# A change to a kernel

A Trainium2 kernel in raw Bass. Each change is traced through the code before it is run; then its result is given, and at the end why.

## The inputs

From the reference program:

~~~python
D_MODEL = 2048
BATCH = 1
SEQ = 256
DEPTH = 1
N_BRANCH = 4
MIX_W = D_MODEL // 4
POOL_GROUPS = 4
POOL_WINDOWS = (2, 4, 8, 16)
POOL_GC = MIX_W // POOL_GROUPS
POOL_OUT = D_MODEL // POOL_GROUPS
CONF_W = MIX_W
CONF_KERNEL = 31
SC_W = MIX_W
SC_KERNEL = 3
FN_GROUPS = 4
FN_GC = MIX_W // FN_GROUPS
OFF_A = 0
OFF_B = OFF_A + MIX_W
OFF_C = OFF_B + 2 * CONF_W
OFF_D = OFF_C + 3 * SC_W
OFF_G = OFF_D + MIX_W
N_IN = OFF_G + N_BRANCH * D_MODEL
N_GROUPS = 4
EXPERTS_PER_GROUP = 8
N_EXPERTS = N_GROUPS * EXPERTS_PER_GROUP
TOP_K = 2
D_EXPERT = D_MODEL // 4
EXPERT_BLOCK = 128
EPS = 1e-6
kernel_name = "hybrid_pool_conformer_shortconv_fnet_hmoe_adaln"
_drawn_inputs = setup_inputs
def setup_inputs(seed: int = 0) -> dict:
    key = jax.random.key(seed)
    ks = iter(jax.random.split(key, 32))
    L, D = DEPTH, D_MODEL
    def nrm(shape, scale):
        return jax.random.normal(next(ks), shape, jnp.float32) * scale
    return {
        "x": nrm((BATCH, SEQ, D), 1.0),
        "c": nrm((BATCH, D), 1.0),
        "ada_w": nrm((L, D, 6 * D), 0.5 * D ** -0.5),
        "ada_b": nrm((L, 6 * D), 0.01),
        "norm1_g": 1.0 + nrm((L, D), 0.02),
        "w_in": nrm((L, D, N_IN), D ** -0.5),
        "pool_w": nrm((L, POOL_GROUPS, POOL_GC, POOL_OUT), POOL_GC ** -0.5),
        "pool_scale": 1.0 + nrm((L, D), 0.02),
        "conf_dw_w": nrm((L, CONF_KERNEL, CONF_W), CONF_KERNEL ** -0.5),
        "conf_dw_b": nrm((L, CONF_W), 0.01),
        "conf_ln_g": 1.0 + nrm((L, CONF_W), 0.02),
        "conf_ln_b": nrm((L, CONF_W), 0.01),
        "conf_w_out": nrm((L, CONF_W, D), CONF_W ** -0.5),
        "sc_conv_w": nrm((L, SC_KERNEL, SC_W), SC_KERNEL ** -0.5),
        "sc_w_out": nrm((L, SC_W, D), SC_W ** -0.5),
        "fnet_w_out": nrm((L, MIX_W, D), MIX_W ** -0.5),
        "w_o": nrm((L, D, D), D ** -0.5),
        "norm2_g": 1.0 + nrm((L, D), 0.02),
        "rg_w": nrm((L, D, N_GROUPS), D ** -0.5),
        "rg_b": nrm((L, N_GROUPS), 0.01),
        "re_w": nrm((L, D, N_EXPERTS), D ** -0.5),
        "re_b": nrm((L, N_EXPERTS), 0.01),
        "exp_w1": nrm((L, N_EXPERTS, D, D_EXPERT), D ** -0.5),
        "exp_w3": nrm((L, N_EXPERTS, D, D_EXPERT), D ** -0.5),
        "exp_w2": nrm((L, N_EXPERTS, D_EXPERT, D), D_EXPERT ** -0.5),
        "final_g": 1.0 + nrm((D,), 0.02),
    }
def setup_inputs(seed=0):
    import zlib
    import numpy as np
    out = dict(_drawn_inputs(seed))
    spreads = {}
    factors = {'pool_scale': 16.62,
     'conf_dw_b': 8.0,
     'conf_ln_g': 21.099,
     'conf_ln_b': 34.809,
     'rg_b': 22.033,
     're_b': 30.777,
     'final_g': 7.459,
     'norm2_g': 4.314}
    for name, (base, spread) in spreads.items():
        noise = np.random.default_rng([zlib.crc32(name.encode()), seed]).standard_normal(out[name].shape)
        drawn = base * np.exp(spread * noise) if base else spread * noise
        out[name] = __import__('jax').numpy.asarray(drawn.astype(out[name].dtype))
    for name, factor in factors.items():
        out[name] = (out[name] * factor).astype(out[name].dtype)
    return out
~~~

## The kernel

This version passes the check below. Parts that the changes do not touch are left out, as marked.

~~~python
from contextlib import ExitStack
import concourse.bass as bass
from concourse import mybir
F32 = mybir.dt.float32
F32R = mybir.dt.float32r
BF16 = mybir.dt.bfloat16
I32 = mybir.dt.int32
ALU = mybir.AluOpType
ACT = mybir.ActivationFunctionType
AX_X = mybir.AxisListType.X
P = 128
D = 2048
S = 256
KT = D // P
TT = S // P
# ... lines 16 to 18 left out
GROUPS, PER_GROUP = 4, 8
NE = GROUPS * PER_GROUP
# ... lines 21 to 23 left out
EPS = 1e-6
# ... lines 25 to 37 left out
NWIN = 64
MAXWIN = S // NWIN
HALF = KT // 2
CHUNKS = 8
PAIRS = S * 2
PADDED = PAIRS + NWIN
MAXPASS = NE + (PAIRS - 1) // (NWIN + 1)
NPT = MAXPASS + 1
C_N1, C_ADA, C_N2 = 0, 16, 112
C_PS, C_DWB, C_LNG, C_LNB, C_SCW = 128, 144, 148, 152, 156
C_DW = 168
C_C = C_DW + CONF_K * MT
N_COL = C_C + KT
SH1, SC1, GT1, SH2, SC2, GT2 = range(6)
# ... lines 52 to 58 stand in the diff
    with ExitStack() as ctx:
        def sb(name, shape, dt=F32):
            return ctx.enter_context(nc.sbuf_tensor(name, shape, dt))
        def sem(name):
            return ctx.enter_context(nc.semaphore(name))
        base = (nc.sbuf_base + 31) // 32 * 32
        ring = sb("ring", [P, N_SLOT, SLOT])
        r_h = sb("r_h", [P, KT * S])
        r_b = sb("r_b", [P, KT * S])
        r_m = sb("r_m", [P, 4096 + 2048 + 2176 + 2048])
        r_c = sb("r_c", [P, N_MIXC])
        keep = sb("keep", [P, N_KEEP])
        col = sb("col", [P, N_COL])
        mod = sb("mod", [P, 6, KT])
        scale1 = sb("scale1", [P, KT])
        scale2 = sb("scale2", [P, KT])
        ccol = col[:, C_C:C_C + KT]
        stat = sb("stat", [P, 32])
# ... lines 77 to 79 left out
        x1 = r_h[:, :].rearrange("p (t d) -> p t d", t=TT)
        brT = r_b[:, :].rearrange("p (b c t) -> p b c t", b=N_BRANCH, c=MT)
        xn2 = r_b[:, :].rearrange("p (t d) -> p t d", t=TT)
# ... lines 83 to 89 stand in the diff
        o = 6144 + MT * (S + CONF_K - 1)
        cxpad = r_m[:, o:o + MT * (S + SC_K - 1)].rearrange("p (c t) -> p c t", c=MT)
        pq = r_m[:, 6144:6144 + 2048].rearrange("p (q n) -> p q n", q=4)
        diag = r_m[:, 8320:8320 + 2048].rearrange("p (c k) -> p c k", c=KT)
        acc = r_m[:, 8320:8320 + 2048]
        iota = r_m[:, 8320:8320 + 512]
        e0 = 9216
        pair_win = r_m[:, 0:256].rearrange("p (t m j) -> p t m j", t=TT, m=2)
        pair_wT = r_m[:, 256:512]
        pass_n = r_m[:, 512:512 + MAXPASS]
        fgrow = r_m[:, 1024:3072]
        gt2row = r_m[:, 6144:7168].rearrange("p (b n) -> p b n", b=2)
        diag2 = r_m[:, 4096:6144].rearrange("p (c k) -> p c k", c=KT)
        selw = r_m[:, 7168:7168 + TT * PADDED].rearrange("p (t j) -> p t j", t=TT)
# ... lines 104 to 110 stand in the diff
        def at(name, shape, dt, offset):
            return nc.alloc_sbuf_tensor_at(name, shape, dt, offset=base + offset)
# ... lines 113 to 126 left out
        xparts = at("xparts", [P, 3, TT, D], BF16, 90112)
        sel = r_c[:, 0:576].bitcast(BF16).rearrange("p (t j) -> p t j", t=TT)
        sel_e = r_c[:, 576:640].bitcast(BF16).rearrange("p (t n) -> p t n", t=TT)
# ... lines 130 to 133 left out
        ident, ones, tri = keep[:, 0:128], keep[:, 128:256], keep[:, 256:384]
        io8 = keep[:, 384:400].rearrange("p (t e) -> p t e", t=TT)
# ... lines 136 to 138 left out
            o = (2 * (part % 2) + v) * PART
            return acc[:, o:o + PART]
# ... lines 141 to 152 stand in the diff
        ec = sb("ec", [32, 16])
        eh = sb("eh", [32, 4, MAXPASS])
        ps = ctx.enter_context(nc.psum_tensor("ps", [P, 8, 512], F32))
        def tiles(b, n=2):
            return ps[:, b:b + n, :].rearrange("p b (h t) -> p (b h) t", t=S)
# ... lines 158 to 198 left out
        inv_ready = sem("inv_ready")
        root_done = sem("root_done")
# ... lines 201 to 203 left out
        x_again = sem("x_again")
        iota_in = sem("iota_in")
# ... lines 206 to 222 stand in the diff
        diag2_ready = sem("diag2_ready")
        gt2_row = sem("gt2_row")
        gt2_saved = sem("gt2_saved")
# ... lines 226 to 233 left out
        sel_ready = sem("sel_ready")
# ... lines 235 to 243 left out
        parts_sub = sem("parts_sub")
        parts_act = sem("parts_act")
        col_done = sem("col_done")
        pass_hot = sem("pass_hot")
        pass_done = sem("pass_done")
        comb_done = sem("comb_done")
        sq_done = sem("sq_done")
# ... lines 251 to 281 left out
        def _(sp):
# ... lines 283 to 369 left out
            for n in range(8):
                if n == 2:
                    sp.wait_ge(g_used, 8 * 16)
                    sp.dma_start(x1, x_v).then_inc(x_again, 16)
                if n == 3:
                    sp.wait_ge(row_done, 2)
                    sp.dma_start(iota, iota_const).then_inc(iota_in, 16)
                    sp.dma_start(rw[:, :, 0:4], rg_w.rearrange("(p k) n -> p k n", p=P)).then_inc(iota_in, 16)
                    sp.dma_start(rw[:, :, 4:36], re_w.rearrange("(p k) n -> p k n", p=P)).then_inc(iota_in, 16)
# ... lines 379 to 399 left out
            sp.wait_ge(y_done, 16)
            for q in range(2):
# ... lines 402 to 410 stand in the diff
            with sp.Fori(1, MAXPASS) as p:
                with sp.If(p < n_pass):
                    before = sp.value_load(etab[0:1, bass.ds(p - 1, 1)], min_val=0, max_val=NE - 1)
                    e = sp.value_load(etab[0:1, bass.ds(p, 1)], min_val=0, max_val=NE - 1)
# ... lines 415 to 426 left out
            for t in range(TT):
                sp.wait_ge(fin_ready, t + 1)
                sp.dma_start(out_v[:, t, :], slot(2)[:, t * D:(t + 1) * D]).then_inc(out_done, 16)
            sp.wait_ge(out_done, 32)
# ... lines 431 to 441 stand in the diff
            pe.wait_ge(const_in, 48)
            for t in range(TT):
                pe.wait_ge(xn_ready, t + 1)
            for b in range(8):
                for k in (2 * b, 2 * b + 1):
                    for t in range(TT):
                        last = nc.tensor.transpose(tiles(b, 1)[:, k % 2, t * P:(t + 1) * P],
# ... lines 449 to 659 left out
            for t in range(TT):
                for n in range(4):
# ... lines 662 to 688 stand in the diff
                    o = 4 * (2 * b + side)
                    last = mm(ps[side * NWIN:(side + 1) * NWIN, 4 + b, :], ones[:, 0:NWIN], diag2[:, o:o + 4, :],
                              start=True, stop=True)
            last.then_inc(gt2_row, 1)
            pe.wait_ge(mask_ready, 1)
            mall = ra[:, :, :, :].rearrange("p t g e -> p t (g e)")
            mm(ps[:, 1, 0:32], tri, mall[:, 0, :], start=True, stop=True)
            mm(ps[:, 1, 32:64], ones, mall[:, 0, :], start=True, stop=False)
            mm(ps[:, 1, 32:64], tri, mall[:, 1, :], start=False, stop=True)
# ... lines 698 to 711 stand in the diff
                    k = half * HALF + kk
                    for t in range(TT):
                        for i in range(3):
                            last = mm(gat[:, kk, :], xparts[:, i, t, k * P:(k + 1) * P], sel_e[:, t, :],
# ... lines 716 to 754 left out
            def first(p, with_second):
                for c in range(4):
                    if c % 2 == 0:
                        pe.wait_ge(xe_ready, 2 * p + c // 2 + 1)
                    for m in range(2):
                        pe.wait_ge(w13_in[2 * c + m], 16 * p + 16)
                    for kk in range(4):
                        k = 4 * c + kk
                        for m in range(2):
                            last = mm(ps[m * NWIN:(m + 1) * NWIN, 2, :], xe[:, k, :],
                                      chunk(2 * c + m)[:, kk * F:(kk + 1) * F],
                                      start=(k == 0), stop=(k == KT - 1))
                    last.then_inc(w13_used, 1)
                    if with_second and c == 0:
                        second(p, 0, 2)
                    if c == 1:
                        pe.wait_ge(sel_ready, p + 2)
                        pe.wait_ge(xe_ready, 2 * p + 2)
                        gather(0)
                        if with_second:
                            second(p, 2, 4)
                    if with_second and c >= 2:
                        for i in range(2):
                            combine(p, 2 * (c - 2) + i)
            pe.sem_inc(w13_used, 4)
# ... lines 780 to 787 stand in the diff
            first(0, False)
            with pe.Fori(1, MAXPASS) as p:
                with pe.If(p < n_pass):
                    pe.wait_ge(xe_ready, 2 * p + 1)
                    gather(1)
                    turn(p)
                    turn_weights(p)
                    first(p, True)
# ... lines 796 to 801 left out
        def _(act):
            A = nc.scalar.activation
# ... lines 804 to 807 left out
            for t in range(TT):
                last = A(r_b[:, t * D:(t + 1) * D], x_in[:, t, :], ACT.Square, accum_out=stat[:, t:t + 1])
                last.then_inc(sq_done, 1)
            act.wait_ge(inv_ready, 1)
            A(stat[:, 2:4], stat[:, 2:4], ACT.Sqrt).then_inc(root_done, 1)
            act.wait_ge(root_done, 1)
            for t in range(TT):
                A(x_in[:, t, :], x_in[:, t, :], ACT.Copy, scale=stat[:, 2 + t:3 + t]).then_inc(xn_ready, 1)
            for b in range(8):
                act.wait_ge(xT_done, b + 1)
                A(r_h[:, b * 512:(b + 1) * 512], ps[:, b, :], ACT.Copy).then_inc(xT_saved, 1)
            act.wait_ge(xT_saved, 8)
            for k in range(KT):
                if k % 4 == 0:
                    act.wait_ge(mod_ready, k // 4 + 1)
                A(hT[:, k, :], hT[:, k, :], ACT.Identity, bias=mod[:, SH1, k:k + 1],
                  scale=scale1[:, k:k + 1]).then_inc(h_ready, 1)
            act.wait_ge(head_used, 10)
            A(tmp[0], ps[:, 0:2, :], ACT.Sigmoid).then_inc(unit_saved, 1)
            act.wait_ge(head_used, 12)
            act.wait_ge(unit_saved, 2)
            A(tmp[0], ps[:, 2:4, :], ACT.Copy).then_inc(unit_saved, 1)
# ... lines 830 to 838 left out
            for m in range(MT):
                A(brT[:, 1, m, :], brT[:, 1, m, :], ACT.Silu, bias=col[:, C_LNB + m:C_LNB + m + 1],
                  scale=col[:, C_LNG + m:C_LNG + m + 1]).then_inc(conf_ready, 1)
# ... lines 842 to 853 left out
            def gate(g, last):
                for j in range(4):
# ... lines 856 to 864 left out
                    A(tmp[n % 2], ps[:, u_bank(n):u_bank(n) + 2, :], ACT.Sigmoid).then_inc(unit_saved, 1)
# ... lines 866 to 892 left out
            for h in range(2):
                act.wait_ge(row_done, h + 1)
                A(gt1row[:, h * 1024:(h + 1) * 1024], ps[:, 4:6, :], ACT.Copy).then_inc(row_saved, 1)
            merged_high(3)
            wo_high(AHEAD)
# ... lines 898 to 930 stand in the diff
                act.wait_ge(gathered, 2 * p + 2)
                A(sel_e, sel[:, :, bass.ds(off, NWIN)], ACT.Copy).then_inc(sel_ready, 1)
            def silu(p):
                act.wait_ge(turned, p)
                A(silu_sb.rearrange("p (f n) -> p f n", f=FT),
                  ps[:, 1, :].rearrange("p (f m n) -> p f m n", f=FT, m=2)[:, :, 0, :], ACT.Silu).then_inc(silu_done, 1)
            def copy_hidden(p):
                act.wait_ge(w13_used, 4 * p + 8)
                A(h_sb, ps[:, 2, :], ACT.Copy).then_inc(h_saved, 1)
            def copy_weights(p):
                act.wait_ge(win_turned, p + 1)
                act.wait_ge(comb_done, 4 * p)
                A(pair_wT, ps[:, 3, 0:S], ACT.Copy).then_inc(wT_ready, 1)
# ... lines 944 to 954 left out
            for t in range(TT):
                for n in range(4):
                    act.wait_ge(added, 4 * n_pass + 2 + 2 * t + n // 2)
                    if t:
                        act.wait_ge(sq_done, 4 + n + 1)
                    A(squares[:, n * MIX:(n + 1) * MIX], x1[:, t, n * MIX:(n + 1) * MIX], ACT.Square,
                      accum_out=stat[:, 8 + 4 * t + n:9 + 4 * t + n]).then_inc(sq_done, 1)
                act.wait_ge(inv_ready, 5 + t)
                A(stat[:, 16 + t:17 + t], stat[:, 16 + t:17 + t], ACT.Sqrt).then_inc(root_done, 1)
        @block.vector
        def _(v):
            V = nc.vector
            steps = [0]
            def step(ins):
                steps[0] += 1
                ins.then_inc(chain_v, 1)
                v.wait_ge(chain_v, steps[0])
# ... lines 972 to 976 left out
            def ada_chunk(s, k, first):
                w = slot(s).rearrange("p (k n) -> p k n", k=2)
                for i in range(2):
                    kk = 2 * k + i
                    if kk == 0:
                        ins = V.tensor_scalar(acc, w[:, i, :], ccol[:, kk:kk + 1], None, ALU.mult)
                    else:
                        ins = V.scalar_tensor_tensor(out=acc, in0=w[:, i, :], scalar=ccol[:, kk:kk + 1], in1=acc,
                                                     op0=ALU.mult, op1=ALU.add)
                    yield ins
            for part in range(4):
                for vec in range(2):
                    total = head_acc(part, vec)
                    for k in range(KT):
# ... lines 991 to 994 left out
                        if k == 0:
                            ins = V.tensor_scalar(total, w, ccol[:, k:k + 1], None, ALU.mult)
                        else:
                            ins = V.scalar_tensor_tensor(out=total, in0=w, scalar=ccol[:, k:k + 1], in1=total,
# ... lines 999 to 1024 left out
            for j in range(CONF_K):
                for m in range(MT):
                    wcol = col[:, C_DW + j * MT + m:C_DW + j * MT + m + 1]
                    if j:
                        v.wait_ge(chain_v, c0 + (j - 1) * MT + m + 1)
                        ins = V.scalar_tensor_tensor(out=brT[:, 1, m, :], in0=vpad[:, m, j:j + S], scalar=wcol,
# ... lines 1031 to 1076 left out
            def ada_one(g, k):
                v.wait_ge(ada_tile[k % 2], 128 * g + 16 * (k // 2 + 1))
                w = slot(ADA)[:, k % 2 * D:(k % 2 + 1) * D]
                if k == 0:
                    ins = V.tensor_scalar(acc, w, ccol[:, k:k + 1], None, ALU.mult)
                else:
                    ins = V.scalar_tensor_tensor(out=acc, in0=w, scalar=ccol[:, k:k + 1], in1=acc, op0=ALU.mult,
# ... lines 1084 to 1116 left out
            def branch_gate(g, last):
                for j in range(4):
# ... lines 1119 to 1137 left out
                    V.tensor_tensor(m, m, gy.rearrange("p (t d) -> p t d", t=TT), ALU.add).then_inc(y_saved, 1)
            def wo_low(y):
                q = (WO0 + y // 4) % W_SLOTS
                v.wait_ge(g_hi_done, 128 + y + 1)
                V.tensor_tensor(g_lo[:, q, (y % 4) * 1024:(y % 4 + 1) * 1024],
                                slot(q)[:, (y % 4) * 1024:(y % 4 + 1) * 1024], g_hi[y % 4].bitcast(F32),
                                ALU.subtract).then_inc(g_lo_done, 1)
# ... lines 1145 to 1153 left out
            V.tensor_tensor(diag, ident.unsqueeze(1).broadcast_to([P, KT, P]),
                            mod[:, GT1, :].unsqueeze(2).broadcast_to([P, KT, P]), ALU.mult).then_inc(diag_ready, 1)
# ... lines 1156 to 1159 left out
                wo_low(y)
            step(V.scalar_tensor_tensor(out=scale2[:, :], in0=mod[:, SC2, :], scalar=1.0, in1=col[:, C_N2:C_N2 + KT],
# ... lines 1162 to 1167 stand in the diff
                for n in range(4):
                    v.wait_ge(wo_done, 4 * t + n + 1)
                    prod = slot(5)[:, (n % 2) * MIX:(n % 2 + 1) * MIX]
# ... lines 1171 to 1185 stand in the diff
                step(V.scalar_tensor_tensor(out=key, in0=key, scalar=-float(PER_GROUP), in1=io8[:, :, 0:n],
# ... lines 1187 to 1285 stand in the diff
            def modulated(p, half):
                ks = slice(half * HALF, (half + 1) * HALF)
                v.wait_ge(gathered, 2 * p + half + 1)
                V.tensor_tensor(xs, gat, wide(scale2[:, ks], HALF), ALU.mult).then_inc(xe_step, 1)
                v.wait_ge(xe_step, 2 * p + half + 1)
                v.wait_ge(w13_used, 4 * p + 2 * half + 2)
                V.tensor_tensor(xe[:, ks, :], xs, wide(mod[:, SH2, ks], HALF), ALU.add).then_inc(xe_ready, 1)
# ... lines 1293 to 1300 left out
            def save_output(p, b):
                v.wait_ge(w2_used, 4 * p + 8)
                v.wait_ge(comb_done, 4 * p)
                V.tensor_tensor(y_sb[:, b, :], ps[:, 4 + b, :], gt2row[:, b, :], ALU.mult).then_inc(ye_saved, 1)
# ... lines 1305 to 1315 left out
            v.sem_inc(added, 5)
            v.sem_inc(ye_saved, 2)
# ... lines 1318 to 1330 stand in the diff
                with v.If(p < n_pass):
                    off = v.value_load(otab[0:1, bass.ds(p, 1)], min_val=0, max_val=PAIRS)
# ... lines 1333 to 1348 left out
            def last_norm(t):
                v.wait_ge(sq_done, 4 + 4 * (t + 1))
# ... lines 1351 to 1353 left out
                V.reciprocal(r, r).then_inc(inv_ready, 1)
                v.wait_ge(root_done, 5 + t)
# ... lines 1356 to 1359 left out
def constants():
    import numpy as np
    i = np.arange(P)
    keep = np.zeros((P, N_KEEP), np.float32)
    keep[:, 0:128] = np.eye(P)
    keep[:, 128:256] = 1.0
    keep[:, 256:384] = i[:, None] < i[None, :]
    keep[:, 384:400] = np.tile(np.arange(8), 2)
# ... lines 1368 to 1374 stand in the diff
        left = w // 2
        lo, hi = np.clip(t - left, 0, S), np.clip(t + w - left, 0, S)
        inside = (t[:, None] >= lo[None, :]) & (t[:, None] < hi[None, :])
        pool[:, q, :] = inside / (hi - lo)[None, :] - np.eye(S)
    a = 2 * np.pi * (np.outer(t, t) % S) / S
    norm = 1 / np.sqrt(S * P)
# ... lines 1381 to 1385 left out
    iota = np.tile(np.arange(512, dtype=np.float32), (P, 1))
# ... lines 1387 to 1403 left out
    return np.ascontiguousarray(np.concatenate(parts, axis=1))
# ... lines 1405 to 1429 left out
~~~

## The check

Each version is built for the chip and then run in the instruction-level simulator with its race detector on. The run must end, and the outputs must be finite and agree with the reference within bounds. A version can fail by a data race, a semaphore race, a deadlock, NaN or inf, wrong values, a read of memory that it has not written, or a refusal by the build. The simulator fills memory that was never written with NaN and refuses most reads of bytes that still belong to an earlier tile.

## Change 1, to the kernel above

~~~diff
--- before.py
+++ after.py
@@ -52,7 +52,9 @@
 K_ID, K_ONE, K_TRI, K_IO8 = 0, 128, 256, 384
 K_II, K_IDX, K_PASS = 400, 464, 465
 K_IO = K_PASS + MAXPASS
-N_KEEP = K_IO + NWIN
+K_W = K_IO + NWIN
+K_EPS = K_W + 3 * MAXWIN
+N_KEEP = K_EPS + 1
 N_MIXC = 1024 * 3 + 256
 def build(nc, x, ada_w, w_in, pool_w, pool_scale, branch_w, w_o, rg_w, re_w, exp_w1, exp_w3, exp_w2, final_g,
           columns, router_b, keep_consts, mix_consts, iota_const, out):
@@ -83,7 +85,8 @@
         xn2_k = r_b[:, :].rearrange("p (t k q) -> p t k q", t=TT, k=KT)
         merged = r_m[:, 0:4096].rearrange("p (j t d) -> p j t d", j=4, t=TT)
         x_in = r_m[:, 0:4096].rearrange("p (t d) -> p t d", t=TT)
-        h2T = r_m[:, 0:4096].rearrange("p (c t) -> p c t", c=KT)
+        x1T = r_m[:, 0:4096].rearrange("p (c t) -> p c t", c=KT)
+        x1_k = x1.rearrange("p t (q k) -> p t k q", k=KT)
         tmp = [r_m[:, 4096:5120], r_m[:, 5120:6144]]
         gt1row = ring[:, 5, 2048:4096]
         vpad = r_m[:, 6144:6144 + MT * (S + CONF_K - 1)].rearrange("p (c t) -> p c t", c=MT)
@@ -104,7 +107,7 @@
         selw2 = r_m[:, 4096:4096 + TT * PAIRS].rearrange("p (t j) -> p t j", t=TT)
         rw = r_m[:, e0:e0 + KT * 36].rearrange("p (c n) -> p c n", c=KT)
         silu_sb = r_m[:, e0 + 576:e0 + 832]
-        logitT = r_m[0:36, e0 + 576:e0 + 832]
+        rws = r_m[:, e0 + 576:e0 + 1152].rearrange("p (c n) -> p c n", c=KT)
         pool_c = r_c[:, 0:2048].rearrange("p (s q t) -> p s q t", s=TT, q=4)
         dftp = r_c[:, 2048:3072].rearrange("p (s n) -> p s n", s=TT)
         dftc = r_c[:, 3072:3328]
@@ -141,12 +144,13 @@
         lg = sb("lg", [P, TT, 36])
         lrow = sb("lrow", [1, 36])
         ra = sb("ra", [P, TT, 4, PER_GROUP])
-        m1 = sb("m1", [P, TT, 4, PER_GROUP])
-        m2 = sb("m2", [P, TT, 4, PER_GROUP])
-        r8 = sb("r8", [P, TT, 5, PER_GROUP])
+        m12 = sb("m12", [P, 2, TT, 4, PER_GROUP])
+        cst = sb("cst", [P, 36])
+        cst_k = sb("cst_k", [P, 36])
+        r8 = sb("r8", [P, TT, 7, PER_GROUP])
         rs = sb("rs", [P, 16, TT])
         ct = sb("ct", [32, 2, P])
-        st = sb("st", [P, 3, NE])
+        stp = sb("stp", [P, NE])
         etab = sb("etab", [1, NPT], I32)
         otab = sb("otab", [1, NPT + 1], I32)
         ntab = sb("ntab", [1, 1], I32)
@@ -206,17 +210,17 @@
         wo_done = sem("wo_done")
         x1_ready = sem("x1_ready")
         xn2_ready = sem("xn2_ready")
-        h2_t = sem("h2_t")
-        h2_ready = sem("h2_ready")
-        h2_readyV = sem("h2_readyV")
-        logit_saved = sem("logit_saved")
-        logit_t = sem("logit_t")
+        rw_scaled = sem("rw_scaled")
+        x1_turned = sem("x1_turned")
+        x1T_ready = sem("x1T_ready")
+        cst_done = sem("cst_done")
         logit_done = sem("logit_done")
         r_exp = sem("r_exp")
         r_ask = sem("r_ask")
         mask_ready = sem("mask_ready")
         pos_done = sem("pos_done")
         cnt_ready = sem("cnt_ready")
+        all_sel = sem("all_sel")
         start_done = sem("start_done")
         table_ready = sem("table_ready")
         selw_ready = sem("selw_ready")
@@ -402,9 +406,9 @@
                 load_w2(0, q)
             sp.wait_ge(table_ready, 1)
             n_pass = sp.value_load(ntab[0:1, 0:1], min_val=NE, max_val=MAXPASS)
-            sp.wait_ge(parts_sub, 2)
-            sp.wait_ge(parts_act, 2)
-            sp.wait_ge(logit_done, 1)
+            sp.wait_ge(parts_sub, 4)
+            sp.wait_ge(parts_act, 4)
+            sp.wait_ge(logit_done, 2)
             sp.dma_start(fgrow, final_g.rearrange("(o d) -> o d", o=1).broadcast_to([P, D])).then_inc(fg_in, 16)
             for q in range(2, 4):
                 load_w2(0, q)
@@ -431,11 +435,14 @@
         @block.gpsimd
         def _(pool):
             pool.dma_start(r_c[:, :], mix_consts).then_inc(mixc_in, 16)
-            pool.wait_ge(parts_act, 1)
-            pool.wait_ge(h2_t, 8)
-            nc.gpsimd.tensor_tensor(xn2, xn2, xparts[:, 0, :, :], ALU.subtract).then_inc(parts_sub, 1)
-            pool.wait_ge(parts_act, 2)
-            nc.gpsimd.tensor_tensor(xparts[:, 2, :, :], xn2, xparts[:, 1, :, :], ALU.subtract).then_inc(parts_sub, 1)
+            for t in range(TT):
+                pool.wait_ge(parts_act, t + 1)
+                nc.gpsimd.tensor_tensor(xn2[:, t, :], xn2[:, t, :], xparts[:, 0, t, :], ALU.subtract
+                                        ).then_inc(parts_sub, 1)
+            for t in range(TT):
+                pool.wait_ge(parts_act, 3 + t)
+                nc.gpsimd.tensor_tensor(xparts[:, 2, t, :], xn2[:, t, :], xparts[:, 1, t, :], ALU.subtract
+                                        ).then_inc(parts_sub, 1)
         @block.tensor
         def _(pe):
             mm = nc.tensor.matmul
@@ -662,27 +669,22 @@
                     for k in (14, 15):
                         last = wo_products(k, t, n)
                     last.then_inc(wo_done, 1)
-            pe.wait_ge(x1_ready, 8)
-            for t in range(TT):
-                pe.wait_ge(xn2_ready, t + 1)
-            for b in range(8):
-                for k in (2 * b, 2 * b + 1):
-                    for t in range(TT):
-                        last = nc.tensor.transpose(tiles(b, 1)[:, k % 2, t * P:(t + 1) * P],
-                                                   xn2_k[:, t, k, :], ident)
-                last.then_inc(h2_t, 1)
-            pe.wait_ge(iota_in, 48)
-            for k in range(KT):
-                if k % 2 == 0:
-                    pe.wait_ge((h2_ready, h2_readyV)[k // 2 % 2], 2 * (k // 4) + 2)
-                mm(ps[0:36, 0, 0:S], rw[:, k, :], h2T[:, k, :], start=(k == 0), stop=False)
-            mm(ps[0:36, 0, 0:S], lrow[0:1, :], ones[0:1, :].unsqueeze(1).broadcast_to([1, TT, P]), start=False,
-               stop=True).then_inc(logit_done, 1)
-            pe.wait_ge(logit_saved, 1)
-            for t in range(TT):
-                last = nc.tensor.transpose(ps[:, 1, t * 36:(t + 1) * 36], logitT[:, t * P:(t + 1) * P],
-                                           ident[0:36, 0:36])
-            last.then_inc(logit_t, 1)
+            for t in range(TT):
+                pe.wait_ge(x1_ready, 4 * t + 4)
+                for b in range(4):
+                    for k in range(4):
+                        last = nc.tensor.transpose(ps[:, 4 * t + b, k * P:(k + 1) * P], x1_k[:, t, 4 * b + k, :], ident)
+                    last.then_inc(x1_turned, 1)
+            pe.wait_ge(rw_scaled, 1)
+            for t in range(TT):
+                pe.wait_ge(x1T_ready, 4 * t + 4)
+                for k in range(KT):
+                    last = mm(ps[:, 2 * t, 0:36], x1T[:, k, t * P:(t + 1) * P], rws[:, k, :], start=(k == 0),
+                              stop=(k == KT - 1))
+                last.then_inc(logit_done, 1)
+                if t == 0:
+                    mm(ps[:, 1, 0:36], ones, cst_k[:, :], start=True, stop=False)
+                    mm(ps[:, 1, 0:36], ones[0:1, :], lrow[0:1, :], start=False, stop=True).then_inc(cst_done, 1)
             pe.wait_ge(diag2_ready, 1)
             for b in range(2):
                 for side in range(2):
@@ -698,14 +700,10 @@
             mm(ps[0:32, 2, 0:P], mall[:, 0, :], ones, start=True, stop=False)
             mm(ps[0:32, 2, 0:P], mall[:, 1, :], ones, start=False, stop=True).then_inc(pos_done, 1)
             pe.wait_ge(cnt_ready, 1)
-            mm(ps[:, 3, 0:32], ct[:, 0, :], tri[0:32, 0:32], start=True, stop=True)
-            mm(ps[0:32, 3, 32:33], tri[0:32, 0:32], ct[:, 0, 0:1], start=True, stop=True)
-            mm(ps[0:32, 3, 33:34], tri[0:32, 0:32], ct[:, 1, 0:1], start=True, stop=True).then_inc(start_done, 1)
-            pe.wait_ge(pass_hot, 1)
-            mm(ps[0:1, 2, 0:MAXPASS], keep[0:32, K_IDX:K_IDX + 1], eh[:, 0, :], start=True, stop=True)
-            mm(ps[0:1, 2, 64:64 + MAXPASS], ones[0:32, 0:1], eh[:, 1, :], start=True, stop=True)
-            mm(ps[:, 2, 192:192 + MAXPASS], ones[0:32, :], eh[:, 3, :], start=True, stop=True)
-            mm(ps[0:1, 2, 128:129], ones[0:32, 0:1], ct[:, 1, 0:1], start=True, stop=True).then_inc(pass_done, 1)
+            mm(ps[:, 3, 0:32], ct[:, 0, :], tri[0:32, 0:32], start=True, stop=True).then_inc(start_done, 1)
+            pe.wait_ge(cnt_ready, 2)
+            mm(ps[0:32, 7, 0:1], tri[0:32, 0:32], ct[:, 0, 0:1], start=True, stop=True)
+            mm(ps[0:32, 7, 1:2], tri[0:32, 0:32], ct[:, 1, 0:1], start=True, stop=True).then_inc(start_done, 1)
             gat = ps[:, 0, :].rearrange("p (c n) -> p c n", n=NWIN)
             def gather(half):
                 for kk in range(HALF):
@@ -780,8 +778,20 @@
             pe.sem_inc(w2_used, 8)
             pe.sem_inc(comb_done, 4)
             pe.wait_ge(sel_ready, 1)
-            pe.wait_ge(parts_sub, 2)
+            pe.wait_ge(parts_sub, 4)
             gather(0)
+            pe.wait_ge(pass_hot, 1)
+            for w in range(MAXWIN):
+                mm(ps[0:1, 6, 0:MAXPASS], keep[0:32, K_IDX:K_IDX + 1], eh[:, w, :], start=(w == 0),
+                   stop=(w == MAXWIN - 1))
+            for w in range(MAXWIN):
+                mm(ps[0:1, 6, 64:64 + MAXPASS], ec[:, 8 + w:9 + w], eh[:, w, :], start=(w == 0),
+                   stop=(w == MAXWIN - 1))
+            mm(ps[0:1, 6, 128:129], ones[0:32, 0:1], ct[:, 1, 0:1], start=True, stop=True)
+            for w in range(MAXWIN):
+                last = mm(ps[:, 6, 192:192 + MAXPASS], ec[:, 12 + w:13 + w].broadcast_to([32, P]), eh[:, w, :],
+                          start=(w == 0), stop=(w == MAXWIN - 1))
+            last.then_inc(pass_done, 1)
             pe.wait_ge(xe_ready, 1)
             gather(1)
             n_pass = pe.value_load(ntab[0:1, 0:1], min_val=NE, max_val=MAXPASS)
@@ -898,33 +908,28 @@
             for y in range(AHEAD + 1, 32):
                 wo_high(y)
             for t in range(TT):
+                r = stat[:, 6 + t:7 + t]
                 act.wait_ge(x1_ready, 4 * t + 4)
                 A(xn2[:, t, :], x1[:, t, :], ACT.Square, accum_out=stat[:, 4 + t:5 + t]).then_inc(sq_done, 1)
-            for t in range(TT):
-                r = stat[:, 6 + t:7 + t]
+                act.wait_ge(sq_done, 3 + t)
+                A(r, stat[:, 4 + t:5 + t], ACT.Sqrt, bias=keep[:, K_EPS:K_EPS + 1], scale=1.0 / D).then_inc(root_done, 1)
+            for t in range(TT):
                 act.wait_ge(inv_ready, 3 + t)
-                A(r, r, ACT.Sqrt).then_inc(root_done, 1)
-                act.wait_ge(root_done, 3 + t)
-                A(xn2_k[:, t, :, :], x1[:, t, :].rearrange("p (q k) -> p k q", k=KT), ACT.Copy,
-                  scale=stat[:, 6 + t:7 + t]).then_inc(xn2_ready, 1)
-            act.wait_ge(xn2_ready, 2)
-            act.wait_ge(x1_ready, 8)
-            A(xparts[:, 0, :, :], xn2, ACT.Copy).then_inc(parts_act, 1)
-            for b in range(0, 8, 2):
-                act.wait_ge(h2_t, b + 1)
-                for k in (2 * b, 2 * b + 1):
-                    A(h2T[:, k, :], tiles(b, 1)[:, k % 2, :], ACT.Identity, bias=mod[:, SH2, k:k + 1],
-                      scale=scale2[:, k:k + 1]).then_inc(h2_ready, 1)
-            act.wait_ge(gt2_row, 1)
-            A(gt2row, ps[:, 4:6, :], ACT.Copy).then_inc(gt2_saved, 1)
+                A(xn2_k[:, t, :, :], x1_k[:, t, :, :], ACT.Copy, scale=stat[:, 6 + t:7 + t]).then_inc(xn2_ready, 1)
+                act.wait_ge(xn2_ready, t + 1)
+                A(xparts[:, 0, t, :], xn2[:, t, :], ACT.Copy).then_inc(parts_act, 1)
             act.wait_ge(r_ask, 1)
             A(r8[:, :, 1, 0:4], r8[:, :, 0, 0:4], ACT.Exp).then_inc(r_exp, 1)
             act.wait_ge(r_ask, 2)
             A(rs[:, 8, :], rs[:, 7, :], ACT.Exp).then_inc(r_exp, 1)
-            act.wait_ge(parts_sub, 1)
-            A(xparts[:, 1, :, :], xn2, ACT.Copy).then_inc(parts_act, 1)
+            for t in range(TT):
+                act.wait_ge(parts_sub, t + 1)
+                A(xparts[:, 1, t, :], xn2[:, t, :], ACT.Copy).then_inc(parts_act, 1)
+            act.wait_ge(all_sel, 1)
+            A(sel_e, sel[:, :, 0:NWIN], ACT.Copy).then_inc(sel_ready, 1)
+            act.wait_ge(gt2_row, 1)
+            A(gt2row, ps[:, 4:6, :], ACT.Copy).then_inc(gt2_saved, 1)
             act.wait_ge(table_ready, 1)
-            A(sel_e, sel[:, :, 0:NWIN], ACT.Copy).then_inc(sel_ready, 1)
             act.sem_inc(wT_ready, 1)
             def select(p):
                 off = act.value_load(otab[0:1, bass.ds(p + 2, 1)], min_val=0, max_val=PAIRS)
@@ -1162,6 +1167,12 @@
                                         op0=ALU.add, op1=ALU.mult))
             V.tensor_tensor(diag2, ident.unsqueeze(1).broadcast_to([P, KT, P]),
                             mod[:, GT2, :].unsqueeze(2).broadcast_to([P, KT, P]), ALU.mult).then_inc(diag2_ready, 1)
+            def by_k(ap):
+                return ap.unsqueeze(2).broadcast_to([P, KT, 36])
+            v.wait_ge(iota_in, 48)
+            step(V.tensor_tensor(rws, rw, by_k(mod[:, SH2, :]), ALU.mult))
+            step(V.tensor_reduce(cst_k[:, :], rws.rearrange("p c n -> p n c"), AX_X, ALU.add))
+            V.tensor_tensor(rws, rw, by_k(scale2[:, :]), ALU.mult).then_inc(rw_scaled, 1)
             v.wait_ge(x_again, 16)
             v.wait_ge(row_saved, 2)
             for t in range(TT):
@@ -1171,15 +1182,19 @@
                     step(V.tensor_tensor(prod, ps[:, 4 * t + n, :], gt1row[:, n * MIX:(n + 1) * MIX], ALU.mult))
                     x1n = x1[:, t, n * MIX:(n + 1) * MIX]
                     V.tensor_tensor(x1n, x1n, prod, ALU.add).then_inc(x1_ready, 1)
-            for t in range(TT):
-                v.wait_ge(sq_done, 3 + t)
-                step(V.tensor_scalar(stat[:, 6 + t:7 + t], stat[:, 4 + t:5 + t], 1.0 / D, EPS, ALU.mult, ALU.add))
-                V.reciprocal(stat[:, 6 + t:7 + t], stat[:, 6 + t:7 + t]).then_inc(inv_ready, 1)
-            for b in range(1, 8, 2):
-                v.wait_ge(h2_t, b + 1)
-                for k in (2 * b, 2 * b + 1):
-                    V.tensor_scalar(h2T[:, k, :], tiles(b, 1)[:, k % 2, :], scale2[:, k:k + 1], mod[:, SH2, k:k + 1],
-                                    ALU.mult, ALU.add).then_inc(h2_readyV, 1)
+            def save_turned(t):
+                for b in range(4):
+                    v.wait_ge(x1_turned, 4 * t + b + 1)
+                    V.tensor_copy(x1T[:, 4 * b:4 * b + 4, t * P:(t + 1) * P],
+                                  ps[:, 4 * t + b, :].rearrange("p (k q) -> p k q", k=4)).then_inc(x1T_ready, 1)
+            def root_inverse(t):
+                v.wait_ge(root_done, 3 + t)
+                r = stat[:, 6 + t:7 + t]
+                V.reciprocal(r, r).then_inc(inv_ready, 1)
+            save_turned(0)
+            root_inverse(0)
+            save_turned(1)
+            root_inverse(1)
             def b8(ap, n):
                 return ap.unsqueeze(2).broadcast_to([P, TT, n])
             def first_of(out_hot, key, least, n):
@@ -1187,99 +1202,77 @@
                                             op0=ALU.mult, op1=ALU.add))
                 step(V.tensor_reduce(least, key, AX_X, ALU.min))
                 step(V.tensor_tensor(out_hot, key, b8(least, n), ALU.is_equal))
-            v.wait_ge(logit_done, 1)
-            V.tensor_copy(logitT, ps[0:36, 0, 0:S]).then_inc(logit_saved, 1)
-            v.wait_ge(logit_t, 1)
-            step(V.tensor_copy(lg[:, :, :], ps[:, 1, 0:72].rearrange("p (t n) -> p t n", t=TT)))
+            v.wait_ge(cst_done, 1)
+            step(V.tensor_copy(cst[:, :], ps[:, 1, 0:36]))
+            v.wait_ge(inv_ready, 4)
+            for t in range(TT):
+                v.wait_ge(logit_done, t + 1)
+                step(V.scalar_tensor_tensor(out=lg[:, t, :], in0=ps[:, 2 * t, 0:36], scalar=stat[:, 6 + t:7 + t],
+                                            in1=cst[:, :], op0=ALU.mult, op1=ALU.add))
             step(V.tensor_reduce(rs[:, 0, :], lg[:, :, 0:4], AX_X, ALU.max))
             V.tensor_tensor(r8[:, :, 0, 0:4], lg[:, :, 0:4], b8(rs[:, 0, :], 4), ALU.subtract).then_inc(r_ask, 1)
             ghot = r8[:, :, 2, 0:4]
             step(V.tensor_tensor(ghot, lg[:, :, 0:4], b8(rs[:, 0, :], 4), ALU.is_equal))
             first_of(ghot, ghot, rs[:, 1, :], 4)
-            v.wait_ge(r_exp, 1)
-            step(V.tensor_reduce(rs[:, 2, :], r8[:, :, 1, 0:4], AX_X, ALU.add))
-            step(V.reciprocal(rs[:, 3, :], rs[:, 2, :]))
-            for t in range(TT):
-                step(V.tensor_tensor(ra[:, t, :, :], lg[:, t, 4:36].rearrange("p (g e) -> p g e", g=4),
-                                     r8[:, t, 2, 0:4].unsqueeze(2).broadcast_to([P, 4, PER_GROUP]), ALU.mult))
-            le = r8[:, :, 0, :]
-            v.wait_ge(r_exp, 1)
-            for t in range(TT):
-                step(V.tensor_reduce(r8[:, t, 0, :], ra[:, t, :, :].rearrange("p g e -> p e g"), AX_X, ALU.add))
-            hot1, hot2, le2 = r8[:, :, 3, :], r8[:, :, 4, :], r8[:, :, 1, :]
+            step(V.tensor_tensor(ra[:, :, :, :], lg[:, :, 4:36].rearrange("p t (g e) -> p t g e", g=4),
+                                 ghot.unsqueeze(3).broadcast_to([P, TT, 4, PER_GROUP]), ALU.mult))
+            le, le2, hot1, hot2 = r8[:, :, 5, :], r8[:, :, 6, :], r8[:, :, 3, :], r8[:, :, 4, :]
+            step(V.tensor_reduce(le, ra[:, :, :, :].rearrange("p t g e -> p t e g"), AX_X, ALU.add))
             step(V.tensor_reduce(rs[:, 4, :], le, AX_X, ALU.max))
             step(V.tensor_tensor(hot1, le, b8(rs[:, 4, :], 8), ALU.is_equal))
             first_of(hot1, hot1, rs[:, 5, :], 8)
             step(V.scalar_tensor_tensor(out=le2, in0=hot1, scalar=-3.0e38, in1=le, op0=ALU.mult, op1=ALU.add))
             step(V.tensor_reduce(rs[:, 6, :], le2, AX_X, ALU.max))
-            step(V.tensor_tensor(rs[:, 7, :], rs[:, 6, :], rs[:, 4, :], ALU.subtract))
-            v.sem_inc(r_ask, 1)
+            V.tensor_tensor(rs[:, 7, :], rs[:, 6, :], rs[:, 4, :], ALU.subtract).then_inc(r_ask, 1)
             step(V.tensor_tensor(hot2, le2, b8(rs[:, 6, :], 8), ALU.is_equal))
             first_of(hot2, hot2, rs[:, 9, :], 8)
-            for t in range(TT):
-                for m, hot in ((m1, 3), (m2, 4)):
-                    step(V.tensor_tensor(m[:, t, :, :], r8[:, t, 2, 0:4].unsqueeze(2).broadcast_to([P, 4, PER_GROUP]),
-                                         r8[:, t, hot, :].unsqueeze(1).broadcast_to([P, 4, PER_GROUP]), ALU.mult))
+            for m, hot in ((0, 3), (1, 4)):
+                step(V.tensor_tensor(m12[:, m, :, :, :], ghot.unsqueeze(3).broadcast_to([P, TT, 4, PER_GROUP]),
+                                     r8[:, :, hot, :].unsqueeze(2).broadcast_to([P, TT, 4, PER_GROUP]), ALU.mult))
             flat = "p t g e -> p (t g e)"
-            V.tensor_tensor(ra[:, :, :, :].rearrange(flat), m1[:, :, :, :].rearrange(flat),
-                            m2[:, :, :, :].rearrange(flat), ALU.add).then_inc(mask_ready, 1)
-            v.wait_ge(r_exp, 2)
-            step(V.tensor_scalar(rs[:, 10, :], rs[:, 8, :], 1.0, None, ALU.add))
-            step(V.reciprocal(rs[:, 10, :], rs[:, 10, :]))
-            step(V.tensor_tensor(rs[:, 11, :], rs[:, 3, :], rs[:, 10, :], ALU.mult))
-            step(V.tensor_tensor(rs[:, 12, :], rs[:, 11, :], rs[:, 8, :], ALU.mult))
+            V.tensor_tensor(ra[:, :, :, :].rearrange(flat), m12[:, 0, :, :, :].rearrange(flat),
+                            m12[:, 1, :, :, :].rearrange(flat), ALU.add).then_inc(mask_ready, 1)
             v.wait_ge(pos_done, 1)
-            step(V.tensor_copy(ct[:, 0, :], ps[0:32, 2, 0:P]))
-            step(V.tensor_scalar(ct[:, 1, :], ct[:, 0, :], float(NWIN), 1.0, ALU.is_gt, ALU.add))
-            for w in range(2, MAXWIN):
-                ins = V.scalar_tensor_tensor(out=ct[:, 1, :], in0=ct[:, 0, :], scalar=float(w * NWIN), in1=ct[:, 1, :],
-                                             op0=ALU.is_gt, op1=ALU.add)
-                if w < MAXWIN - 1:
-                    step(ins)
-            ins.then_inc(cnt_ready, 1)
+            V.tensor_copy(ct[:, 0, :], ps[0:32, 2, 0:P]).then_inc(cnt_ready, 1)
+            v.wait_ge(cnt_ready, 1)
+            c_w, c_off, c_over = (keep[0:32, K_W + i * MAXWIN:K_W + (i + 1) * MAXWIN] for i in range(3))
+            active, first_w, off_w, cnt_w = (ec[:, i * MAXWIN:(i + 1) * MAXWIN] for i in range(4))
+            count = ct[:, 0, 0:1].broadcast_to([32, MAXWIN])
+            step(V.tensor_tensor(active, count, c_over, ALU.is_gt))
+            V.tensor_reduce(ct[:, 1, 0:1], active, AX_X, ALU.add).then_inc(cnt_ready, 1)
             v.wait_ge(start_done, 1)
-            v.wait_ge(cnt_ready, 1)
-            step(V.tensor_copy(st[:, 0, :], ps[:, 3, 0:32]))
-            step(V.tensor_copy(ec[:, 0:2], ps[0:32, 3, 32:34]))
-            passes = keep[0:32, K_PASS:K_PASS + MAXPASS]
-            for w in range(MAXWIN):
-                step(V.tensor_scalar(ec[:, 2:3], ec[:, 1:2], float(w), None, ALU.add))
-                step(V.tensor_scalar(ec[:, 3:4], ct[:, 1, 0:1], float(w), None, ALU.is_gt))
-                step(V.tensor_scalar(ec[:, 4:5], ec[:, 0:1], float(w * NWIN), None, ALU.add))
-                step(V.tensor_scalar(ec[:, 5:6], ct[:, 0, 0:1], -float(w * NWIN), None, ALU.add))
-                hot = eh[:, 2, :] if w else eh[:, 0, :]
-                step(V.tensor_scalar(hot, passes, ec[:, 2:3], ec[:, 3:4], ALU.is_equal, ALU.mult))
-                if w == 0:
-                    step(V.tensor_scalar(eh[:, 1, :], hot, ec[:, 4:5], None, ALU.mult))
-                    step(V.tensor_scalar(eh[:, 3, :], hot, ec[:, 5:6], None, ALU.mult))
-                else:
-                    step(V.scalar_tensor_tensor(out=eh[:, 1, :], in0=hot, scalar=ec[:, 4:5], in1=eh[:, 1, :],
-                                                op0=ALU.mult, op1=ALU.add))
-                    step(V.scalar_tensor_tensor(out=eh[:, 3, :], in0=hot, scalar=ec[:, 5:6], in1=eh[:, 3, :],
-                                                op0=ALU.mult, op1=ALU.add))
-                    step(V.tensor_tensor(eh[:, 0, :], eh[:, 0, :], hot, ALU.add))
+            mall = ra[:, :, :, :].rearrange("p t g e -> p t (g e)")
+            st = stp[:, :].unsqueeze(1).broadcast_to([P, TT, NE])
+            step(V.tensor_copy(stp[:, :], ps[:, 3, 0:32]))
+            step(V.tensor_tensor(mall, ps[:, 1, 0:64].rearrange("p (t e) -> p t e", t=TT), st, ALU.add))
+            for m in range(2):
+                mm_ = m12[:, m, :, :, :].rearrange("p t g e -> p t (g e)")
+                step(V.tensor_tensor(mm_, mm_, mall, ALU.mult))
+                step(V.tensor_reduce(rs[:, 13 + m, :], mm_, AX_X, ALU.add))
+            every = ones.unsqueeze(1).broadcast_to([P, 4, P])
+            iota4 = iota.rearrange("p (a b) -> p a b", a=4)
+            for t in range(TT):
+                s4 = sel[:, t, 0:PAIRS].rearrange("p (a b) -> p a b", a=4)
+                step(V.scalar_tensor_tensor(out=s4, in0=iota4, scalar=rs[:, 13, t:t + 1], in1=every,
+                                            op0=ALU.is_equal, op1=ALU.mult))
+                step(V.scalar_tensor_tensor(out=s4, in0=iota4, scalar=rs[:, 14, t:t + 1], in1=s4,
+                                            op0=ALU.is_equal, op1=ALU.add))
+            v.sem_inc(all_sel, 1)
+            v.wait_ge(cnt_ready, 2)
+            v.wait_ge(start_done, 2)
+            step(V.tensor_tensor(first_w, ps[0:32, 7, 1:2].broadcast_to([32, MAXWIN]), c_w, ALU.add))
+            step(V.tensor_tensor(off_w, ps[0:32, 7, 0:1].broadcast_to([32, MAXWIN]), c_off, ALU.add))
+            step(V.tensor_tensor(cnt_w, count, c_off, ALU.subtract))
+            def by_pass(ap):
+                return ap.unsqueeze(2).broadcast_to([32, MAXWIN, MAXPASS])
+            passes = keep[0:32, K_PASS:K_PASS + MAXPASS].unsqueeze(1).broadcast_to([32, MAXWIN, MAXPASS])
+            step(V.tensor_tensor(eh[:, :, :], passes, by_pass(first_w), ALU.is_equal))
+            step(V.tensor_tensor(eh[:, :, :], eh[:, :, :], by_pass(active), ALU.mult))
             v.sem_inc(pass_hot, 1)
-            mall = ra[:, :, :, :].rearrange("p t g e -> p t (g e)")
-            for t in range(TT):
-                step(V.tensor_tensor(mall[:, t, :], ps[:, 1, t * 32:(t + 1) * 32], st[:, 0, :], ALU.add))
-            for m, r in ((m1, 13), (m2, 14)):
-                mm_ = m[:, :, :, :].rearrange("p t g e -> p t (g e)")
-                step(V.tensor_tensor(mm_, mm_, mall, ALU.mult))
-                step(V.tensor_reduce(rs[:, r, :], mm_, AX_X, ALU.add))
+            step(V.memset(sel[:, :, PAIRS:PADDED], 0.0))
+            step(V.memset(selw[:, :, PAIRS:PADDED], 0.0))
             step(V.memset(otab[:, :], 0))
             step(V.memset(etab[:, :], 0))
-            v.wait_ge(pass_done, 1)
-            step(V.tensor_copy(etab[0:1, 0:MAXPASS], ps[0:1, 2, 0:MAXPASS]))
-            step(V.tensor_copy(otab[0:1, 1:1 + MAXPASS], ps[0:1, 2, 64:64 + MAXPASS]))
-            step(V.tensor_copy(ntab[:, :], ps[0:1, 2, 128:129]))
-            step(V.tensor_copy(pass_n, ps[:, 2, 192:192 + MAXPASS]))
-            v.wait_ge(iota_in, 48)
-            for t in range(TT):
-                step(V.tensor_scalar(sel[:, t, 0:PAIRS], iota, rs[:, 13, t:t + 1], None, ALU.is_equal))
-                step(V.scalar_tensor_tensor(out=sel[:, t, 0:PAIRS], in0=iota, scalar=rs[:, 14, t:t + 1],
-                                            in1=sel[:, t, 0:PAIRS], op0=ALU.is_equal, op1=ALU.add))
-            step(V.memset(sel[:, :, PAIRS:PADDED], 0.0))
-            v.sem_inc(table_ready, 1)
             gat = ps[:, 0, :].rearrange("p (c n) -> p c n", n=NWIN)
             def wide(ap, n):
                 return ap.unsqueeze(2).broadcast_to([P, n, NWIN])
@@ -1318,13 +1311,25 @@
             v.sem_inc(win_turned, 1)
             for half in range(2):
                 modulated(0, half)
+            v.wait_ge(pass_done, 1)
+            step(V.tensor_copy(etab[0:1, 0:MAXPASS], ps[0:1, 6, 0:MAXPASS]))
+            step(V.tensor_copy(otab[0:1, 1:1 + MAXPASS], ps[0:1, 6, 64:64 + MAXPASS]))
+            step(V.tensor_copy(ntab[:, :], ps[0:1, 6, 128:129]))
+            step(V.tensor_copy(pass_n, ps[:, 6, 192:192 + MAXPASS]))
+            v.sem_inc(table_ready, 1)
+            v.wait_ge(r_exp, 2)
+            step(V.tensor_reduce(rs[:, 2, :], r8[:, :, 1, 0:4], AX_X, ALU.add))
+            step(V.reciprocal(rs[:, 3, :], rs[:, 2, :]))
+            step(V.tensor_scalar(rs[:, 10, :], rs[:, 8, :], 1.0, None, ALU.add))
+            step(V.reciprocal(rs[:, 10, :], rs[:, 10, :]))
+            step(V.tensor_tensor(rs[:, 11, :], rs[:, 3, :], rs[:, 10, :], ALU.mult))
+            step(V.tensor_tensor(rs[:, 12, :], rs[:, 11, :], rs[:, 8, :], ALU.mult))
             v.wait_ge(gt2_saved, 1)
             for t in range(TT):
                 sw, sw2 = selw[:, t, 0:PAIRS], selw2[:, t, :]
                 step(V.tensor_scalar(sw, iota, rs[:, 13, t:t + 1], rs[:, 11, t:t + 1], ALU.is_equal, ALU.mult))
                 step(V.tensor_scalar(sw2, iota, rs[:, 14, t:t + 1], rs[:, 12, t:t + 1], ALU.is_equal, ALU.mult))
                 step(V.tensor_tensor(sw, sw, sw2, ALU.add))
-            step(V.memset(selw[:, :, PAIRS:PADDED], 0.0))
             n_pass = v.value_load(ntab[0:1, 0:1], min_val=NE, max_val=MAXPASS)
             modulated(1, 0)
             with v.Fori(1, MAXPASS) as p:
@@ -1368,7 +1373,10 @@
     keep[:, K_II:K_II + 64] = i[:, None] % 64 == np.arange(64)
     keep[:, K_IDX] = i
     keep[:, K_PASS:K_IO] = np.arange(MAXPASS)
-    keep[:, K_IO:] = np.arange(NWIN)
+    keep[:, K_IO:K_W] = np.arange(NWIN)
+    w = np.arange(MAXWIN)
+    keep[:, K_W:K_EPS] = np.concatenate([w, w * NWIN, np.where(w > 0, w * NWIN, -1)])
+    keep[:, K_EPS] = EPS
     t = np.arange(S)
     pool = np.zeros((S, 4, S))
     for q, w in enumerate(POOL_WINDOWS):
~~~

### Trace

1. The diff in order.
 - Constants: `keep` gains K_W (12 columns) and K_EPS.
 - Views: `h2T` becomes `x1T` (r_m 0:4096), `x1_k` is added, and `logitT` becomes `rws` (r_m 9792:10368).
 - Tiles: `m12`, `cst`, `cst_k` and `stp` are new, and `r8` has 7 rows.
 - Semaphores: `rw_scaled`, `x1_turned`, `x1T_ready`, `cst_done` and `all_sel` replace the h2 and logit ones.
 - SP: waits on parts and `logit_done` are recounted.
 - Pool: the subtractions are split by t.
 - PE: x1 is transposed into banks 0-7, logits go to banks 0 and 2, cst to bank 1, starts to bank 3, pass starts to bank 7 and tables to bank 6 after `gather(0)`.
 - ACT: the root comes before the reciprocal, parts go by t, and the first `sel_e` copy comes ahead of `table_ready`.
 - Vector: scaled router weights, new logits, batched masks, early `sel`, and tables written after `modulated(0, ...)`.
 - Host: constants for K_W and K_EPS.

2. Space and `rws`. r_m is 4096+2048+2176+2048 = 10368 columns, and `rws` ends at 9216+1152 = 10368. It shares columns with `diag` (8320:10368). Could PE still be reading `diag`? Vector waits `iota_in` 48, and SP issued those loads only after `row_done` 2. `silu_sb` reuses the bytes only after `turned`, which follows the logits on PE. Closed.

3. Banks for x1. For t=0 PE waits `x1_ready` 4 and writes banks 0-3, which Vector has read as wo outputs 0-3. For t=1 it waits 8 and writes banks 4-7. `save_turned(0)` overwrites r_m 0:4096, where `merged` was; `x1_turned` comes from transposes that follow all wo products on PE, and the Trainium skill's TensorE page says MATMULs complete in program order. Logit t=0 to bank 0 and cst to bank 1 wait `x1T_ready` 4; logit t=1 to bank 2 waits 8. The gt2 rows in banks 4-5 follow that wait of 8. No overlap is left.

4. Norm counts. `sq_done` stands at 2, then 3 and 4. `root_done` and `inv_ready` stood at 2 by the old waits of 3+t, and become 3 and 4. ACT computes sqrt(sum/D + EPS), and Vector takes the reciprocal at `root_done` 3 and 4. `last_norm` still expects 5+t. PE needs only `x1_ready` for its transposes, so `save_turned(1)` cannot form a cycle with ACT. The EPS column belongs to `keep`, loaded before the `const_in` wait that PE passes before its first transposes, and ACT follows those by `xT_done`.

5. Logit algebra. `x1T[:, k, :]` holds d = 16q+k, matching `rw` as "(p k) n". The result is r * sum(x1 * scale2 * rw) + sum(SH2 * rw) + bias. `cst_k` is finished by a `step` before `rw_scaled`. The algebra equals the old router.

6. Parts. Pool waits `parts_act` 1 and 2, then 3 and 4; ACT produces 1, 2, waits `parts_sub` 1 and 2, then produces 3, 4. PE waits `parts_sub` 4, which implies every part is written. Closed by the counts.

7. Masks and pass tables. MAXPASS = 32 + 511//65 = 39. For w=0, `c_over` is -1, so every expert is active, as with the old base count of 1. For w=1..3 the thresholds are 64, 128, 192. `eh` holds one hot row per w, and summing four matmuls gives e, offset and remaining count. The four groups in bank 6 run one after another on disjoint columns, so each `start` clears only bits of finished groups. `ec` columns 8-15 are written before `pass_hot`.

8. Early `sel`. Vector finishes both t with `step`, then `all_sel` 1; ACT copies columns 0:64 while Vector later clears 512:576, which is disjoint. The `selw` clear touches r_m 7680:7744 and 8256:8320, outside gt2row (6144:7168) and iota (8320 on). No conflict.

9. The readers of `ntab`. The old ACT order was `act.wait_ge(table_ready, 1)` and then the `sel_e` copy with `then_inc(sel_ready, 1)`. PE's `pe.wait_ge(sel_ready, 1)` therefore implied that the tables were written. The new ACT order gives `sel_ready` 1 after `all_sel` 1, ahead of its `table_ready` wait. Does PE get another wait before it loads `ntab`? Its lines are now `pe.wait_ge(sel_ready, 1)`, `pe.wait_ge(parts_sub, 4)`, `gather(0)`, `pe.wait_ge(pass_hot, 1)`, the table matmuls with `pass_done`, `pe.wait_ge(xe_ready, 1)`, `gather(1)`, `n_pass = pe.value_load(ntab[0:1, 0:1], ...)`. None names `table_ready`.

10. What those waits imply. `pass_hot` is incremented before any table copy. `xe_ready` 1 is incremented by `modulated(0, 0)`. Vector then runs `modulated(0, 1)`, whose first wait is `gathered` 2, the result of `gather(1)`. Only after that come `v.wait_ge(pass_done, 1)` and `V.tensor_copy(ntab[:, :], ps[0:1, 6, 128:129])`. PE's load stands directly behind `gather(1)` and needs nothing more. Vector still has the second half's multiply and add and two table copies ahead of the `ntab` write. Hence PE's load reaches `ntab` first.

11. Is there anything in `ntab` then? Vector clears `otab` and `etab` by memset, but not `ntab`; its sole printed writer is the copy after `pass_done`. So PE loads bytes never written, with declared bounds 32 to 39, and the fill pattern does not fit them. The same pair is also unordered, so it is a data race by definition, with the read ahead of the write in time.

12. Other readers. SP and ACT wait `table_ready` 1 before loading, and Vector loads after its own `step` waits. Only PE lost the ordering.

13. Weighing. Router, banks, counts and parts close. PE's load of `ntab` is unguarded, and the write stands behind work that needs `gather(1)` first. The forecast is an early read of unwritten memory; a data-race report on the same two accesses is the near alternative.

Verdict before the run: it reads memory that it has not written, or goes out of bounds (chance of passing: 4 in 100).

### Result

The version read memory that it had not written, or went out of bounds.

~~~text
RuntimeError: Attempt to read data for sbuf tensor ntab (id: 38) accessed memory that's uninitialized
~~~

## Trying a fix

Steps 9 to 11 found it. The message's ntab is PE's `value_load` behind `gather(1)`, uninitialized because Vector writes it only after `pass_done`. PE needs `table_ready` 1 directly before the load; ahead of `gather(1)` it would deadlock, since Vector's `modulated(0, 1)` awaits `gathered` 2.

~~~diff
--- before.py
+++ after.py
@@ -795,4 +795,5 @@
             pe.wait_ge(xe_ready, 1)
             gather(1)
+            pe.wait_ge(table_ready, 1)
             n_pass = pe.value_load(ntab[0:1, 0:1], min_val=NE, max_val=MAXPASS)
             first(0, False)
~~~

Vector increments `table_ready` after the stepped copy into `ntab`, so PE's load follows the write. PE has already issued the table matmuls and `gather(1)`, all that Vector still needs from it, so no cycle forms. The wait also orders Vector's reads of bank 6 before PE's later work. No tile or count changes. The remaining risk is a second fault, hidden by the early stop, in the pass loop or the final norms. Chance of passing: 88 in 100.

The patched version passed the check.

The run confirms that the wait ends the uninitialized read and that no deadlock or further fault shows in the simulator; the patched version was not run on a chip. The patch cures the fault and keeps the early `sel_e` copy. It also holds the start of `first(0, False)` behind Vector's table copies. By the printed lines, the wait and the load could also stand behind `first(0, False)`.

## Why change 1 failed

The rule comes from the code: a load needs an ordering after the write of its bytes. In the passing kernel ACT waited `table_ready` 1 before the `sel_e` copy, so PE's `pe.wait_ge(sel_ready, 1)` covered the table.

A chip would be harmed (not run): PE would most likely take a stale `n_pass` and disagree with the other engines on the pass count. The Trainium skill's architecture overview says engines run in parallel and synchronise only through semaphores.

The trace in hindsight. The forecast was right, and by the true cause: steps 9 to 11, with step 10 deciding.

One side claim is false. Step 3: "`save_turned(0)` overwrites r_m 0:4096"; with `t * P:(t + 1) * P` at t=0 it writes 128 of every 256 columns, 2048 in all, and `save_turned(1)` the rest. Its ordering argument stands.

Step 4's starting values for `inv_ready` and `root_done` rest on left-out increments, inferred from the old waits. The pass of the patched version supports the conclusions of steps 2 to 8 in the simulator. Step 11's race remark is about the same pair; the message reports the uninitialized read. No second fault showed.

To carry over. When a signal is moved ahead of a wait on the engine that raises it, list every consumer of that signal and check which of them relied on the dropped wait for other data, here PE's load of `ntab` behind `sel_ready`.
